# A change to a kernel

A Trainium2 kernel in raw Bass. Each change is traced through the code before it is run; then its result is given, and at the end why.

## The inputs

From the reference program:

~~~python
D_MODEL = 1024
BATCH = 1
SEQ = 256
DEPTH = 2
MIX_WIDTH = D_MODEL
GMLP_WIDTH = MIX_WIDTH // 2
N_GMLP_HEADS = 8
GMLP_HEAD_DIM = GMLP_WIDTH // N_GMLP_HEADS
CHUNK = 128
DIFF_WIDTH = MIX_WIDTH - GMLP_WIDTH
N_DIFF_HEADS = 4
DIFF_V_DIM = DIFF_WIDTH // N_DIFF_HEADS
DIFF_HEAD_DIM = DIFF_V_DIM // 2
BLOCK_Q = 128
IN_WIDTH = 2 * GMLP_WIDTH + 3 * DIFF_WIDTH
D_FF = ((8 * D_MODEL // 3 + 127) // 128) * 128
N_EXPERTS = 8
TOP_K = 2
D_FF_EXPERT = D_FF
N_DENSE = (DEPTH + 1) // 2
N_MOE = DEPTH // 2
N_MOD = 6
EPS = 1e-6
kernel_name = "hybrid_gmlp_diffattn_moe_adaln"
_drawn_inputs = setup_inputs
def setup_inputs(seed: int = 0) -> dict:
    key = jax.random.key(seed)
    ks = jax.random.split(key, 32)
    f32 = jnp.float32
    nrm = lambda k, shape, s: jax.random.normal(k, shape, f32) * s
    D = D_MODEL
    return {
        "x": nrm(ks[0], (BATCH, SEQ, D), 1.0),
        "c": nrm(ks[1], (BATCH, D), 1.0),
        "w_ada": nrm(ks[2], (DEPTH, D, N_MOD * D), 0.5 * D ** -0.5),
        "b_ada": nrm(ks[3], (DEPTH, N_MOD * D), 0.02),
        "norm1_g": 1.0 + nrm(ks[4], (DEPTH, D), 0.02),
        "norm2_g": 1.0 + nrm(ks[5], (DEPTH, D), 0.02),
        "w_in": nrm(ks[6], (DEPTH, D, IN_WIDTH), D ** -0.5),
        "w_out": nrm(ks[7], (DEPTH, MIX_WIDTH, D), MIX_WIDTH ** -0.5),
        "gmlp_vnorm_g": 1.0 + nrm(ks[8], (DEPTH, GMLP_WIDTH), 0.02),
        "gmlp_ws": nrm(ks[9], (DEPTH, N_GMLP_HEADS, CHUNK, CHUNK), CHUNK ** -0.5),
        "gmlp_bs": 1.0 + nrm(ks[10], (DEPTH, N_GMLP_HEADS, CHUNK), 0.1),
        "lam_q1": nrm(ks[11], (DEPTH, DIFF_HEAD_DIM), 0.1),
        "lam_k1": nrm(ks[12], (DEPTH, DIFF_HEAD_DIM), 0.1),
        "lam_q2": nrm(ks[13], (DEPTH, DIFF_HEAD_DIM), 0.1),
        "lam_k2": nrm(ks[14], (DEPTH, DIFF_HEAD_DIM), 0.1),
        "diff_subln_g": 1.0 + nrm(ks[15], (DEPTH, DIFF_V_DIM), 0.02),
        "ffn_w_gate": nrm(ks[16], (N_DENSE, D, D_FF), D ** -0.5),
        "ffn_w_up": nrm(ks[17], (N_DENSE, D, D_FF), D ** -0.5),
        "ffn_w_down": nrm(ks[18], (N_DENSE, D_FF, D), D_FF ** -0.5),
        "w_router": nrm(ks[19], (N_MOE, D, N_EXPERTS), D ** -0.5),
        "moe_w_gate": nrm(ks[20], (N_MOE, N_EXPERTS, D, D_FF_EXPERT), D ** -0.5),
        "moe_w_up": nrm(ks[21], (N_MOE, N_EXPERTS, D, D_FF_EXPERT), D ** -0.5),
        "moe_w_down": nrm(ks[22], (N_MOE, N_EXPERTS, D_FF_EXPERT, D), D_FF_EXPERT ** -0.5),
        "final_g": 1.0 + nrm(ks[23], (D,), 0.02),
    }
def setup_inputs(seed=0):
    import zlib
    import numpy as np
    out = dict(_drawn_inputs(seed))
    spreads = {}
    factors = {'norm1_g': 7.039,
     'norm2_g': 3.762,
     'gmlp_vnorm_g': 8.0,
     'lam_q1': 4.446,
     'lam_k1': 4.929,
     'lam_q2': 6.103,
     'lam_k2': 5.383,
     'diff_subln_g': 25.076,
     'final_g': 8.525}
    for name, (base, spread) in spreads.items():
        noise = np.random.default_rng([zlib.crc32(name.encode()), seed]).standard_normal(out[name].shape)
        drawn = base * np.exp(spread * noise) if base else spread * noise
        out[name] = __import__('jax').numpy.asarray(drawn.astype(out[name].dtype))
    for name, factor in factors.items():
        out[name] = (out[name] * factor).astype(out[name].dtype)
    return out
~~~

## The kernel

This version passes the check below. Parts that the changes do not touch are left out, as marked.

~~~python
import math
from contextlib import ExitStack
import numpy as np
import concourse.bass as bass
from concourse import mybir
from concourse.alu_op_type import AluOpType as ALU
ACT = mybir.ActivationFunctionType
AX = mybir.AxisListType
F32 = mybir.dt.float32
F32R = mybir.dt.float32r
I32 = mybir.dt.int32
U32 = mybir.dt.uint32
P = 128
D = 1024
KT = D // P
SEQ = 256
NT = SEQ // P
DEPTH = 2
GW = 512
NG = 8
GD = GW // NG
NH = 4
DV = 128
DH = 64
INW = 2 * GW + 3 * NH * DV
FF = 2816
NE = 8
FB = 256
NBLK = FF // FB
CB = 512
EPS = 1e-6
NEG = -1e30
# ... lines 33 to 53 left out
    for layer in range(DEPTH):
# ... lines 55 to 83 left out
def trunk(nc, t, out):
# ... lines 85 to 90 left out
    S_IN = [0, 0]
    S_OUT = [0, 0]
    S_IN[0] = 0
    S_OUT[0] = S_IN[0] + 4 * (INW // CB)
    S_FFN = S_OUT[0] + 4 * (D // CB)
    S_IN[1] = S_FFN + EXPERT_SPLITS
# ... lines 97 to 104 left out
    with ctx:
        at = [(nc.sbuf_base + 63) // 64 * 64]
        def sb(name, shape, dt=F32, offset=None):
            size = int(np.prod(shape[1:])) * 4
            size = (size + 31) // 32 * 32
            where = at[0] if offset is None else offset
            assert where + size <= nc.sbuf_usable_end, (name, where + size)
            h = nc.alloc_sbuf_tensor_at(name, shape, dt, offset=where)
            if offset is None:
                at[0] += size
            return h
        raw = sb("raw", [P, RING, CHUNK])
        w_hi = sb("w_hi", [P, NB, SUB], F32R)
        w_lo = sb("w_lo", [P, NB, SUB], F32R)
        mod = sb("mod", [P, 6, D])
        at_mod = at[0] - 6 * D * 4
# ... lines 121 to 130 stand in the diff
        ada_lo = sb("ada_lo", [P, CB], F32R)
        ada_acc2 = sb("ada_acc2", [P, CB], offset=at[0] - CB * 4)
        ada_acc = sb("ada_acc", [P, CB])
        ada_hi = sb("ada_hi", [P, CB], F32R)
        b_rows = sb("b_rows", [P, CB])
        silu_c = sb("silu_c", [P, KT])
        c_rows = sb("c_rows", [KT, P])
# ... lines 138 to 144 stand in the diff
        lam_exp = sb("lam_exp", [P, 2, DEPTH])
        lam = sb("lam", [P, DEPTH])
        w_route = sb("w_route", [P, KT, NE])
        base = at[0]
        hT_hi = sb("hT_hi", [P, KT, SEQ], F32R)
        hT_lo = sb("hT_lo", [P, KT, SEQ], F32R)
        z = sb("z", [P, NT, INW])
        wsT = sb("wsT", [P, NG, P])
        ws_raw = sb("ws_raw", [P, NG, P])
        at_ws = at[0] - NG * P * 4
        aT = sb("aT", [P, 3 * P], offset=at_ws)
        subln = sb("subln", [P, DV])
        gstat = sb("gstat", [P, 4 * NG * NT])
        hstat = sb("hstat", [P, 2, 16])
# ... lines 159 to 164 stand in the diff
        kT = sb("kT", [P, NH, SEQ], offset=o); o += NH * SEQ * 4
        prob = sb("prob", [P, 2, 2, 3 * P], offset=o); o += 2 * 2 * 3 * P * 4
        vsq = sb("vsq", [P, GW], offset=o); o += GW * 4
        assert o <= base + 2 * KT * SEQ * 4
        zbase = base + 2 * KT * SEQ * 4
# ... lines 170 to 189 left out
        m_acc = sb("m_acc", [P, NT, D], offset=o)
# ... lines 191 to 213 left out
        mask = sb("mask", [P, NT, NE], offset=o); o += 64
# ... lines 215 to 227 left out
            if b < NB:
                return more_lo[:, b, :] if b < 2 else more_lo2[:, :]
            return w_lo[:, (s - NB_MOE) % NB, :]
# ... lines 231 to 236 stand in the diff
            return ctx.enter_context(nc.semaphore(name))
        chunk_in = [sem(f"chunk_in{i}") for i in range(RING)]
        hi_done = sem("hi_done")
        split_done = sem("split_done")
        split_used = sem("split_used")
# ... lines 242 to 254 left out
        consts = sem("consts")
        pool_step = sem("pool_step")
# ... lines 257 to 262 left out
        ada_mm = sem("ada_mm")
# ... lines 264 to 272 left out
        z_out = sem("z_out")
        ws_mm = sem("ws_mm")
        ws_out = sem("ws_out")
        qk_mm = sem("qk_mm")
        qk_out_a = sem("qk_out_a")
        qk_out_v = sem("qk_out_v")
# ... lines 279 to 318 left out
        count_mm = sem("count_mm")
# ... lines 320 to 340 left out
        def chunk_source(c):
            kind, layer, j, half = c
# ... lines 343 to 393 left out
        def _(sp):
            sp.dma_start(c_rows[:, :], t["c"][0].rearrange("(k p) -> k p", p=P)).then_inc(first_in, 16)
            sp.wait_ge(pool_step, 1)
# ... lines 397 to 412 left out
            def load_expert(e, turn):
                for j, (kind, b) in enumerate(EXPERT):
# ... lines 415 to 419 left out
                    slot, _ = slot_count(kind, n)
                    src = expert_source(e, kind, b)
                    sp.dma_start(raw[:, slot, :].rearrange("p (k n) -> p k n", n=src.shape[2]), src)\
                      .then_inc(chunk_in[slot], 16)
            with sp.Fori(0, NE) as e:
                load_expert(e, e)
            sp.wait_ge(rounds_done, 1)
            n_turns = sp.value_load(rounds[0:1, 0:1], min_val=NE, max_val=2 * NE)
            with sp.If(n_turns > NE):
                with sp.Fori(0, NE) as e:
                    load_expert(e, e + NE)
            sp.wait_ge(out_ready, 2 * NT)
            sp.dma_start(out.rearrange("(a p) d -> p a d", p=P), h_tok[:, :, :]).then_inc(out_sent, 16)
            sp.wait_ge(out_sent, 16)
# ... lines 434 to 455 stand in the diff
            def load_gain(i):
                pool.wait_ge(gain_used, 2 * i)
                broadcast(gain[:, :], gains[i], gain_in)
            def bias(first, last):
                for i in range(first, last):
# ... lines 461 to 464 left out
                    pool.tensor_scalar(ada_bias[:, :], b_rows[:, :], ident[:, row:row + 1], 0.0, ALU.mult, ALU.add)\
                        .then_inc(bias_in, 1)
            def shift_h(i, dst, piece, quarters=(0, 2)):
                for n in quarters:
                    a, half = BY_HALF[n]
                    pool.wait_ge(h_scaled, 4 * i + n + 1)
                    cols = slice(CB * half, CB * half + CB)
                    pool.tensor_tensor(dst[:, a, cols], dst[:, a, cols], mod[:, piece, cols], ALU.add).then_inc(h_done, 1)
# ... lines 473 to 480 left out
            def v_squares(layer):
                pool.wait_ge(z_out, NT * ((INW // CB) * layer + 2))
# ... lines 483 to 501 left out
            pool.wait_ge(consts, 1)
# ... lines 503 to 539 left out
            pool.memset(m_acc[:, :, :], 0.0).then_inc(m_add, 1)
            add_to_x(3, BY_TILE, f_scaled)
        @blk.scalar
        def _(act):
            steps = [0]
            def then(ins):
                steps[0] += 1
                ins.then_inc(act_step, 1)
                act.wait_ge(act_step, steps[0])
            def split_hi(s, src, like, base=0):
                buffers = NB if s < S_MOE else NB_MOE
                if s >= NB:
                    act.wait_ge(split_used, base + (s - buffers + 1))
# ... lines 553 to 557 left out
            def wait_chunk(kind, n, base=0):
                slot, count = slot_count(kind, n)
                act.wait_ge(chunk_in[slot], base + count)
            def std_of_rows(i, junk):
                order = BY_HALF if i % 2 else BY_TILE
                for n, (a, half) in enumerate(order):
# ... lines 564 to 567 left out
                    cols = slice(CB * half, CB * half + CB)
# ... lines 569 to 582 left out
            def modulation_hi():
# ... lines 584 to 586 left out
                act.wait_ge(ada_mm, i)
# ... lines 588 to 596 left out
            act.wait_ge(consts, 5)
            for layer in range(DEPTH):
                std_of_rows(2 * layer, h_tok)
                def z_block(j):
                    act.wait_ge(split_used, S_IN[layer] + 4 * (j + 1))
                    if j == INW // CB - 1:
                        act.wait_ge(vstat_done, NT * (layer + 1))
                    for a in range(NT):
                        act.activation(z[:, a, CB * j:CB * j + CB], bank[2 * (j % 2) + a][:, :],
                                       ACT.Gelu_apprx_tanh if j < 2 else ACT.Copy).then_inc(z_out, 1)
                for j in range(INW // CB):
                    for half in range(2):
                        n = WHERE[("in", layer, j, half)]
                        wait_chunk("in", n)
                        for q in range(2):
                            split_hi(S_IN[layer] + 4 * j + 2 * half + q,
                                     raw[:, n % RING, q * SUB:(q + 1) * SUB], flat)
                            beside(3 * layer, 4 * j + 2 * half + q)
                        if half == 0 and j:
                            if BESIDE_IN[layer][j - 1]:
                                modulation_hi()
                            z_block(j - 1)
                        if half == 0 and j == INW // CB - 1:
                            act.wait_ge(vstat_done, NT * (layer + 1))
# ... lines 621 to 631 stand in the diff
                def exponentials(h):
                    st = hstat[:, h % 2, :]
                    act.wait_ge(negmax, NH * layer + h + 1)
                    for m in range(2):
                        for a in range(NT):
                            cols = slice(0, P) if a == 0 else slice(P, 3 * P)
                            act.activation(prob[:, h % 2, m, cols], bank[2 * (h % 2) + m][:, cols], ACT.Exp,
                                           bias=st[:, 4 + 2 * m + a:5 + 2 * m + a], scale=DH ** -0.5,
                                           accum_out=st[:, 8 + 2 * m + a:9 + 2 * m + a]).then_inc(exp_done, 1)
                exponentials(0)
                for h in range(NH):
                    if h + 1 < NH:
                        exponentials(h + 1)
                    act.wait_ge(at_mm, NH * layer + h + 1)
                    act.activation(aT[:, :], bank[4 + h % 2][:, 0:3 * P], ACT.Copy).then_inc(at_out, 1)
                    act.wait_ge(o_mm, NH * layer + h + 1)
                    act.activation(z[:, :, 2 * GW + DV * h:2 * GW + DV * h + DV],
                                   bank[6][:, FB * (h % 2):FB * (h % 2) + FB].rearrange("p (a n) -> p a n", a=NT),
                                   ACT.Copy).then_inc(o_out, 1)
                    for a in range(NT):
                        c0 = FB * (h % 2) + DV * a
                        act.activation(vsq[:, DV * a:DV * a + DV], bank[6][:, c0:c0 + DV], ACT.Square,
                                       accum_out=gstat[:, 32 + NH * a + h:33 + NH * a + h]).then_inc(osq_done, 1)
                act.wait_ge(osq_done, NT * NH * (layer + 1))
                act.activation(gstat[:, 40:48], gstat[:, 32:40], ACT.Sqrt, bias=eps_col[:, 0:1],
                               scale=1.0 / DV).then_inc(ostd_done, 1)
# ... lines 658 to 669 left out
                if layer == 0:
                    for b in range(NBLK + 1):
# ... lines 672 to 688 left out
                        if b < NBLK:
                            for a in range(NT):
                                if a == 0:
                                    act.wait_ge(gu_mm, b + 1)
                                else:
                                    act.wait_ge(split_used, S_FFN + split_in_block(b, 3) + 1)
# ... lines 695 to 704 left out
            act.activation(e2[:, :, :], gap[:, :, :], ACT.Exp).then_inc(gexp_done, 1)
            def gathered_hi(base):
                for half in range(2):
                    act.wait_ge(ga_mm, base * 4 + half + 1)
# ... lines 709 to 711 left out
            def expert_out_hi(turn):
                act.wait_ge(put_done, turn * 2 + 2)
                act.wait_ge(zero_mm, 1)
                act.wait_ge(split_used, turn * EXPERT_SPLITS + S_MOE)
# ... lines 716 to 726 left out
            with act.Fori(0, n_turns) as i:
                ring = i * (16 * EXPERT_CHUNKS // RING)
                splits = i * EXPERT_SPLITS
                blocks = i * NBLK
                def silu_of(b):
                    act.wait_ge(split_used, splits + (S_MOE + split_in_block(b, 3) + 1))
                    act.activation(m_silu[:, :], bank[4 + b % 2][:, 0:FB], ACT.Silu).then_inc(m_sl, 1)
                def hidden_hi(b):
                    act.wait_ge(m_tm, blocks + (b + 1))
# ... lines 736 to 767 left out
        def _(dve):
            steps = [0]
            def then(ins):
                steps[0] += 1
                ins.then_inc(dve_step, 1)
# ... lines 773 to 784 left out
            def ada_out_block():
# ... lines 786 to 789 left out
                dst = mod[:, piece, CB * half:CB * half + CB]
                src = bank[6] if i in (1, 3) else bank[7]
                dve.wait_ge(ada_mm, i + 1)
# ... lines 793 to 804 left out
                else:
                    dve.tensor_copy(dst, src[:, :]).then_inc(ada_out, 1)
            def ada_half(half, tiles=range(4)):
                i = ada_no[0]
                layer, j = ADA[i]
                acc = ada_acc2[:, :] if i < 4 and i % 2 else ada_acc[:, :]
                start = 2 if i < 4 else 0
                if half == 0 and tiles[0] == start:
                    if 2 <= i <= 4:
                        dve.wait_ge(ada_mm, i - 1)
# ... lines 815 to 819 left out
                for q in tiles:
                    k = 4 * half + q
                    first = half == 0 and q == start
                    ins = dve.scalar_tensor_tensor(
                        out=acc, in0=raw[:, n % RING, CB * q:CB * q + CB], scalar=silu_c[:, k:k + 1],
                        in1=ada_bias[:, :] if first else acc, op0=ALU.mult, op1=ALU.add)
                    if first:
                        ins.then_inc(bias_used, 1)
# ... lines 828 to 830 left out
                    else:
                        ins.then_inc(split_done, 2)
# ... lines 833 to 847 left out
            def norm(i, a_piece, b_piece, dst, quarters=range(4)):
                order = BY_HALF if a_piece is not None else BY_TILE
                for n in quarters:
# ... lines 851 to 854 left out
                    cols = slice(CB * half, CB * half + CB)
# ... lines 856 to 859 left out
                    if b_piece is not None and n % 2:
                        dve.wait_ge(h_scaled, 4 * i + n + 1)
                        dve.tensor_tensor(dst[:, a, cols], dst[:, a, cols], mod[:, b_piece, cols], ALU.add).then_inc(h_own, 1)
# ... lines 863 to 872 left out
            def scale_updates(stage, order, src, piece, ready, dst):
                for n, (a, half) in enumerate(order):
# ... lines 875 to 877 left out
                    dve.tensor_tensor(dst[:, n % 2, :], src(a, half), mod[:, piece, CB * half:CB * half + CB],
                                      ALU.mult).then_inc(ys_done, 1)
                    if n % 2:
                        dve.wait_ge(ys_done, 4 * stage + n + 1)
                        xs = x[:, a, CB * half:CB * half + CB]
                        dve.tensor_tensor(xs, xs, dst[:, 1, :], ALU.add).then_inc(x_own, 1)
            dve.wait_ge(silu_c_done, 1)
            dve.wait_ge(pool_step, 6)
            for n in range(4):
                for half in range(2):
                    ada_half(half, (2, 3))
                ada_flush()
                ada_lo_no[0] += 1
                if n == 2:
# ... lines 892 to 898 stand in the diff
                for j in range(INW // CB):
                    for half in range(2):
                        n = WHERE[("in", layer, j, half)]
                        for q in range(2):
                            split_lo(S_IN[layer] + 4 * j + 2 * half + q, taken(n, q),
# ... lines 904 to 920 left out
                        if (j, half) == (1, 1):
                            for g in range(2):
                                dve.wait_ge(ws_mm, 2 * layer + g + 1)
                                dve.tensor_tensor(wsT[:, 4 * g:4 * g + 4, :],
                                                  bank[4 + g][:, :].rearrange("p (g n) -> p g n", g=4),
                                                  upto[:, :].unsqueeze(1).to_broadcast([P, 4, P]), ALU.mult).then_inc(ws_out, 1)
# ... lines 927 to 929 left out
                        if (j, half) == (3, 1):
                            for a in range(NT):
                                dve.wait_ge(v_step, NT * layer + a + 1)
                                dve.tensor_reduce(gstat[:, NG * a:NG * a + NG],
                                                  z[:, a, 4 * CB:5 * CB].rearrange("p (g n) -> p g n", g=NG),
                                                  axis=AX.X, op=ALU.add).then_inc(vstat_done, 1)
                        if (j, half) == (INW // CB - 1, 0):
                            dve.wait_ge(vstd_done, layer + 1)
# ... lines 938 to 947 stand in the diff
                    for m in range(2):
                        for a in range(NT):
                            cols = slice(0, P) if a == 0 else slice(P, 3 * P)
                            ins = dve.reduce_max(st[:, 2 * m + a:2 * m + a + 1], bank[2 * (h % 2) + m][:, cols], AX.X)
                            if m + a == 2:
                                then(ins)
                    dve.tensor_scalar(st[:, 4:8], st[:, 0:4], -DH ** -0.5, None, ALU.mult).then_inc(negmax, 1)
                def head_maps(h):
                    st = hstat[:, h % 2, :]
                    p1, p2 = prob[:, h % 2, 0, :], prob[:, h % 2, 1, :]
                    dve.wait_ge(exp_done, 4 * (NH * layer + h + 1))
                    then(dve.reciprocal(st[:, 12:16], st[:, 8:12]))
                    then(dve.tensor_tensor(st[:, 14:16], st[:, 14:16], lam[:, layer:layer + 1].to_broadcast([P, 2]), ALU.mult))
                    parts = [slice(0, P), slice(P, 3 * P)]
                    for a in range(NT):
                        ins = dve.tensor_scalar(p2[:, parts[a]], p2[:, parts[a]], st[:, 14 + a:15 + a], None, ALU.mult)
                        if a:
                            then(ins)
                    for a in range(NT):
                        ins = dve.scalar_tensor_tensor(out=p1[:, parts[a]], in0=p1[:, parts[a]],
                                                       scalar=st[:, 12 + a:13 + a], in1=p2[:, parts[a]],
                                                       op0=ALU.mult, op1=ALU.subtract)
                    ins.then_inc(a_done, 1)
# ... lines 971 to 1011 left out
                scale_updates(2 * layer, BY_HALF, lambda a, half: bank[2 * half + a][:, :], G1,
                              lambda a, half: dve.wait_ge(split_used, S_OUT[layer] + 4 * (half + 1)), y_scaled)
                if layer == 0:
# ... lines 1015 to 1043 left out
                    scale_updates(1, BY_TILE, lambda a, half: bank[2 * a + half][:, :], G2,
                                  lambda a, half: dve.wait_ge(split_used, S_FFN + EXPERT_SPLITS), y_scaled)
# ... lines 1046 to 1059 left out
            dve.tensor_tensor(mask[:, :, :], hit[:, :, 0, :], hit[:, :, 1, :], ALU.add).then_inc(mask_done, 1)
# ... lines 1061 to 1070 left out
            dve.wait_ge(count_mm, 1)
# ... lines 1072 to 1081 left out
            def gathered_lo(base):
                for half in range(2):
                    dve.wait_ge(ga_mm, base * 4 + (2 + half + 1))
# ... lines 1085 to 1092 left out
            def expert_add(turn):
                dve.wait_ge(m_add, turn * 4 + 1)
                for half in range(2):
                    dve.wait_ge(m_sc, turn * 2 + (half + 1))
                    for a in range(NT):
                        acc = m_acc[:, a, CB * half:CB * half + CB]
                        dve.tensor_tensor(acc, acc, bank[((2, 3), (5, 7))[half][a]][:, :], ALU.add).then_inc(m_add, 1)
# ... lines 1100 to 1107 left out
            with dve.Fori(0, n_turns) as i:
                splits = i * EXPERT_SPLITS
                blocks = i * NBLK
                def gated(b):
                    dve.wait_ge(m_sl, blocks + (b + 1))
                    dve.tensor_tensor(m_act[:, :], m_silu[:, :], bank[4 + b % 2][:, FB:2 * FB], ALU.mult)\
                       .then_inc(m_ac, 1)
                def hidden_lo(b):
                    dve.wait_ge(m_th, blocks + (b + 1))
# ... lines 1117 to 1150 left out
        def _(pe):
            def three(dst, a_hi, a_lo, b_hi, b_lo, first, last):
                pe.matmul(dst, a_hi, b_hi, start=first, stop=False)
                pe.matmul(dst, a_lo, b_hi, start=False, stop=False)
                return pe.matmul(dst, a_hi, b_lo, start=False, stop=last)
            ada_no = [4]
            def ada_first(i, half):
                dst = bank[7 - i % 2][:, :]
# ... lines 1159 to 1162 left out
                for q in range(2):
                    last = pe.matmul(dst, silu_b[:, half, q, :], raw[:, n % RING, CB * q:CB * q + CB],
                                     start=(half == 0 and q == 0), stop=False)
                last.then_inc(start_read, 1)
                if half == 1:
                    pe.wait_ge(split_done, taken(n, 1))
                    acc = ada_acc2 if i % 2 else ada_acc
                    pe.matmul(dst, ones[:, :], acc[:, :], start=False, stop=True).then_inc(ada_mm, 1)
            def ada_sum():
                i = ada_no[0]
                ada_no[0] += 1
                layer, j = ADA[i]
                pe.wait_ge(ada_split, i - 3)
                pe.wait_ge(ada_out, i)
                pe.matmul(bank[7][:, :], ones_r[:, :], ada_hi[:, :], start=True, stop=False)
                pe.matmul(bank[7][:, :], ones_r[:, :], ada_lo[:, :], start=False, stop=True).then_inc(ada_mm, 1)
            def keep_warm(n, b=7):
                for _ in range(n):
                    pe.matmul(bank[b][:, :].rearrange("p (g n) -> p g n", g=4), ones_r[:, :],
                              ones_r[:, :].unsqueeze(1).to_broadcast([P, 4, P]), start=True, stop=True)
            def transposes(i, half, src, ready):
                for a in range(NT):
                    ready(a)
                    for k in range(4):
                        last = pe.transpose(tr_bank(i, half, a)[:, P * k:P * k + P], src(a, 4 * half + k), ident[:, :])
                    last.then_inc(tr_mm, 1)
# ... lines 1189 to 1194 stand in the diff
                        if j == 0 and sub in (0, 2):
# ... lines 1196 to 1201 stand in the diff
                            pe.wait_ge(mixer_in, 48 * (layer + 1))
                            for half in range(2):
                                for g in range(4):
                                    last = pe.transpose(bank[4 + half][:, P * g:P * g + P], ws_raw[:, 4 * half + g, :], ident[:, :])
                                last.then_inc(ws_mm, 1)
                        s = s0 + 4 * j + sub
                        pe.wait_ge(split_done, taken(WHERE[(kind, layer, j, sub // 2)], sub % 2))
                        if sub == 0:
                            evacuated(j)
                        for a in range(NT):
                            for kk in range(2):
                                k = 2 * sub + kk
                                cols = slice(CB * kk, CB * kk + CB)
                                last = three(bank[2 * (j % 2) + a][:, :], hT_hi[:, k, P * a:P * a + P],
# ... lines 1216 to 1222 stand in the diff
            for n in range(4):
                for half in range(2):
                    if (n, half) == (3, 1):
                        h_transposes(0, 0, 0)
                    ada_first(n, half)
            for layer in range(DEPTH):
                if layer:
                    keep_warm(WARM_NORM, 6)
                    h_transposes(3, 2, 0)
                def z_free(j):
                    if j >= 2:
# ... lines 1234 to 1246 stand in the diff
                            dst = bank[2 * (h % 2) + m]
                            cols = slice(0, P) if a == 0 else slice(P, 3 * P)
                            rows = slice(DH * m, DH * m + DH)
                            pe.matmul(dst[:, cols], qT[rows, h, P * a:P * a + P], kT[rows, h, 0:P * (a + 1)],
                                      start=(a == 0), stop=False, skip_group_check=True)
# ... lines 1252 to 1258 stand in the diff
                pe.wait_ge(qk_out_v, NT * (layer + 1))
                scores(0)
                scores(1)
                pe.wait_ge(ws_out, 2 * (layer + 1))
                pe.wait_ge(v_done, NT * (layer + 1))
                for half in range(2):
                    for g in range(4):
                        gg = 4 * half + g
                        last = pe.matmul(bank[4 + half][:, 2 * GD * g:2 * GD * g + 2 * GD].rearrange("p (a n) -> p a n", a=NT),
                                         wsT[:, gg, :], z[:, :, GW + GD * gg:GW + GD * gg + GD], start=True, stop=True)
                    last.then_inc(vm_mm, 1)
                for h in range(NH):
                    keep_warm(WARM_HEAD)
                    pe.wait_ge(a_done, NH * layer + h + 1)
                    if h < 2:
                        pe.wait_ge(ua_done, 8 * layer + 4 * (h + 1))
                    for i in range(3):
                        last = pe.transpose(bank[4 + h % 2][:, P * i:P * i + P], prob[:, h % 2, 0, P * i:P * i + P], ident[:, :])
                    last.then_inc(at_mm, 1)
                    if h + 2 < NH:
                        scores(h + 2)
                    pe.wait_ge(at_out, NH * layer + h + 1)
                    if h:
                        pe.wait_ge(osq_done, NT * (NH * layer + h))
                    v0 = 2 * GW + 2 * NH * DV + DV * h
                    dst = FB * (h % 2)
# ... lines 1285 to 1288 left out
                def mix_tile(a, k):
                    c0 = P * k if k < 4 else 2 * GW + P * (k - 4)
# ... lines 1291 to 1293 left out
                def o_transposes():
                    transposes(tr, 1, mix_tile, lambda a: pe.wait_ge(ob_done, NH * (NT * layer + a + 1)))
# ... lines 1296 to 1301 left out
                if layer == 0:
                    keep_warm(WARM_NORM, 6)
                    h_transposes(2, 1, 0)
                    for b in range(NBLK + 1):
                        for q in range(4):
                            if q == 3 and b and BESIDE_FFN[b - 1]:
                                ada_sum()
                            if b < NBLK:
# ... lines 1310 to 1327 left out
                                last.then_inc(split_used, 1)
# ... lines 1329 to 1335 left out
                        if b:
                            pe.wait_ge(fT_lo_done, b)
                            for c in range(2):
                                s = S_FFN + down_split(b - 1, c)
                                pe.wait_ge(split_done, taken(WHERE[("down", 0, b - 1, 0)], c))
                                for a in range(NT):
                                    for half in range(2):
                                        cols = slice(CB * half, CB * half + CB)
                                        last = three(bank[2 * a + half][:, :], fT_hi[:, a, P * c:P * c + P],
                                                     fT_lo[:, a, P * c:P * c + P], hi_of(s)[:, cols], lo_of(s)[:, cols],
                                                     b == 1 and c == 0, b == NBLK and c == 1)
                                last.then_inc(split_used, 1)
            for half in range(2):
                for a in range(NT):
                    wait_quarter(pe, (h_done, h_own), 3, 2 * half + a)
                    for k in range(4):
                        last = pe.transpose(bank[2 * a + half][:, P * k:P * k + P],
                                            m_htok[:, a, P * (4 * half + k):P * (4 * half + k) + P], ident[:, :])
# ... lines 1354 to 1356 left out
            for a in range(NT):
                for k in range(KT):
                    last = pe.matmul(bank[4][:, NE * a:NE * a + NE], r_hT[:, k, P * a:P * a + P], w_route[:, k, :],
                                     start=(k == 0), stop=(k == KT - 1))
            last.then_inc(logit_mm, 1)
            pe.wait_ge(mask_done, 1)
            pe.matmul(bank[4][:, 32:32 + NE], before[:, :], mask[:, 0, :], start=True, stop=True)
            pe.matmul(bank[4][:, 40:40 + NE], ones[:, :], mask[:, 0, :], start=True, stop=False)
            pe.matmul(bank[4][:, 40:40 + NE], before[:, :], mask[:, 1, :], start=False, stop=True)
            pe.matmul(bank[4][:, 64:64 + NE], ones[:, :], mask[:, 0, :], start=True, stop=False)
            pe.matmul(bank[4][:, 64:64 + NE], ones[:, :], mask[:, 1, :], start=False, stop=True).then_inc(count_mm, 1)
            def gather():
                for g, src in enumerate((htok_hi, htok_lo)):
                    for half in range(2):
                        dst = bank[(2, 3, 5, 7)[2 * g + half]]
                        for k in range(4):
                            c0 = P * (4 * half + k)
                            for a in range(NT):
                                last = pe.matmul(dst[:, P * k:P * k + P], src[:, a, c0:c0 + P], pick[:, a, :],
                                                 start=(a == 0), stop=(a == NT - 1))
                        last.then_inc(ga_mm, 1)
            def scatter(turn):
# ... lines 1379 to 1381 left out
                for half in range(2):
                    cols = slice(CB * half, CB * half + CB)
                    pe.wait_ge(m_yl, turn * 2 + (half + 1))
                    for a in range(NT):
                        dst = bank[((2, 3), (5, 7))[half][a]][:, :]
                        pe.matmul(dst, put[:, a, :], y_hi[:, cols], start=True, stop=False)
                        last = pe.matmul(dst, put[:, a, :], y_lo[:, cols], start=False, stop=True)
                    last.then_inc(m_sc, 1)
            pe.wait_ge(pick_done, 4)
            gather()
            pe.wait_ge(m_add, 1)
            for half in range(2):
                last = pe.matmul(bank[half][:, :], ones[:, :], m_acc[:, 0, 0:CB], start=True, stop=True)
            last.then_inc(zero_mm, 1)
            pe.wait_ge(rounds_done, 1)
            n_turns = pe.value_load(rounds[0:1, 0:1], min_val=NE, max_val=2 * NE)
            with pe.Fori(0, n_turns) as i:
                splits = i * EXPERT_SPLITS
                blocks = i * NBLK
                pe.wait_ge(ga_hi, i * 2 + 2)
                pe.wait_ge(ga_lo, i * 2 + 2)
                for b in range(NBLK + 1):
                    if b == 1:
                        pe.wait_ge(m_add, i * 4 + 5)
                    for q in range(4):
                        if b < NBLK:
# ... lines 1408 to 1415 left out
                            last.then_inc(split_used, 1)
                        if q == 2 and b == 0:
                            scatter(i)
                        if b and q == 1 + SILU_AFTER[min(b, NBLK - 1)]:
                            pe.wait_ge(m_ac, blocks + b)
# ... lines 1421 to 1434 left out
                    if b:
                        pe.wait_ge(m_tl, blocks + b)
                        for c in range(2):
                            s = S_MOE + down_split(b - 1, c)
                            pe.wait_ge(split_done, splits + taken(N0 + EWHERE[("down", b - 1)], c))
                            for half in range(2):
                                cols = slice(CB * half, CB * half + CB)
# ... lines 1442 to 1444 left out
                            last.then_inc(split_used, 1)
# ... lines 1446 to 1462 left out
~~~

## The check

Each version is built for the chip and then run in the instruction-level simulator with its race detector on. The run must end, and the outputs must be finite and agree with the reference within bounds. A version can fail by a data race, a semaphore race, a deadlock, NaN or inf, wrong values, a read of memory that it has not written, or a refusal by the build. The simulator fills memory that was never written with NaN and refuses most reads of bytes that still belong to an earlier tile.

## Change 1, to the kernel above

~~~diff
--- before.py
+++ after.py
@@ -121,10 +121,12 @@
         x = sb("x", [P, NT, D])
         gain = sb("gain", [P, D])
         ident = sb("ident", [P, P])
-        ones = sb("ones", [P, P])
+        ones_r = sb("ones_r", [P, P], F32R)
+        ones = sb("ones", [P, P], offset=at[0] - P * 4)
+        ident_r = sb("ident_r", [P, P], F32R)
         before = sb("before", [P, P])
         upto = sb("upto", [P, P])
-        future = sb("future", [P, P])
+        future = sb("future", [P, P], F32R)
         slot_no = sb("slot_no", [P, P])
         at_ada = at[0]
         ada_bias = sb("ada_bias", [P, CB])
@@ -138,7 +140,6 @@
         eps_col = sb("eps_col", [P, 1])
         ssq = sb("ssq", [P, 2, NT])
         mean0 = sb("mean0", [P, NT])
-        ones_r = sb("ones_r", [P, P], F32R)
         std = sb("std", [P, NT])
         rstd = sb("rstd", [P, NT])
         lam_sum = sb("lam_sum", [P, 2, DEPTH])
@@ -159,6 +160,8 @@
         vgain = sb("vgain", [P, GW], offset=at_ws + NG * P * 2)
         lam_rows = sb("lam_rows", [P, 4, DEPTH, DH], offset=base + 2 * KT * SEQ * 4 + NT * INW * 4)
         slot_int = sb("slot_int", [P, P], I32, offset=base)
+        raw_ones = sb("raw_ones", [P, P], offset=base + P * 4)
+        raw_future = sb("raw_future", [P, P], offset=base + 2 * P * 4)
         bsT = sb("bsT", [P, NG])
         o = base
         qT = sb("qT", [P, NH, SEQ], offset=o); o += NH * SEQ * 4
@@ -231,6 +234,8 @@
         bank = [ctx.enter_context(nc.psum_tensor(f"bank{i}", [P, 512], F32)) for i in range(8)]
         def wait_quarter(engine, sems, stage, n):
             engine.wait_ge(sems[n % 2], 2 * stage + n // 2 + 1)
+        def qk_bank(part, a):
+            return bank[(4, 5, 6, 2)[2 * part + a]]
         def tr_bank(i, half, a):
             return bank[2 + a] if half == 0 else bank[(0 if i == 2 else 4) + a]
         def sem(name):
@@ -434,22 +439,25 @@
         @blk.gpsimd
         def _(pool):
             pool.memset(b_rows[:, :], 0.0).then_inc(pool_step, 1)
-            pool.memset(ones[:, :], 1.0).then_inc(pool_step, 1)
+            pool.memset(raw_ones[:, :], 1.0).then_inc(pool_step, 1)
             pool.memset(ident[:, :], 0.0).then_inc(pool_step, 1)
-            pool.memset(future[:, :], 0.0).then_inc(pool_step, 1)
+            pool.memset(raw_future[:, :], 0.0).then_inc(pool_step, 1)
             pool.memset(eps_col[:, :], EPS).then_inc(pool_step, 1)
             pool.iota(slot_int[:, :], pattern=[[1, P]], base=0, channel_multiplier=0).then_inc(pool_step, 1)
             pool.wait_ge(pool_step, 6)
             pool.affine_select(out=ident[:, :], in_=ident[:, :], compare_op=ALU.not_equal, fill=1.0,
                                base=0, pattern=[[-1, P]], channel_multiplier=1).then_inc(consts, 1)
-            pool.affine_select(out=before[:, :], in_=ones[:, :], compare_op=ALU.is_gt, fill=0.0,
+            pool.affine_select(out=before[:, :], in_=raw_ones[:, :], compare_op=ALU.is_gt, fill=0.0,
                                base=0, pattern=[[1, P]], channel_multiplier=-1).then_inc(consts, 1)
-            pool.affine_select(out=upto[:, :], in_=ones[:, :], compare_op=ALU.is_ge, fill=0.0,
+            pool.affine_select(out=upto[:, :], in_=raw_ones[:, :], compare_op=ALU.is_ge, fill=0.0,
                                base=0, pattern=[[1, P]], channel_multiplier=-1).then_inc(consts, 1)
-            pool.affine_select(out=future[:, :], in_=future[:, :], compare_op=ALU.is_ge, fill=NEG,
+            pool.affine_select(out=raw_future[:, :], in_=raw_future[:, :], compare_op=ALU.is_ge, fill=NEG,
                                base=0, pattern=[[-1, P]], channel_multiplier=1).then_inc(consts, 1)
             pool.tensor_copy(slot_no[:, :], slot_int[:, :]).then_inc(consts, 1)
-            pool.tensor_copy(ones_r[:, :], ones[:, :]).then_inc(consts, 1)
+            pool.tensor_copy(ones_r[:, :], raw_ones[:, :]).then_inc(consts, 1)
+            pool.wait_ge(consts, 4)
+            pool.tensor_copy(ident_r[:, :], ident[:, :]).then_inc(consts, 1)
+            pool.tensor_copy(future[:, :], raw_future[:, :]).then_inc(consts, 1)
             def broadcast(dst, row, signal):
                 pool.dma_start(dst, row.partition_broadcast(P)).then_inc(signal, 16)
             gains = [t["norm1_g"][0], t["norm2_g"][0], t["norm1_g"][1], t["norm2_g"][1], t["final_g"]]
@@ -621,11 +629,12 @@
                             act.activation(gstat[:, 16:32], gstat[:, 0:16], ACT.Sqrt, bias=eps_col[:, 0:1],
                                            scale=1.0 / GD).then_inc(vstd_done, 1)
                 modulation_hi()
-                z_block(INW // CB - 1)
+                act.wait_ge(split_used, S_IN[layer] + 4 * (INW // CB))
                 for a in range(NT):
                     act.wait_ge(qk_mm, 4 * layer + a + 1)
-                    act.activation(qT[:, :, P * a:P * a + P], bank[a][:, :].rearrange("p (h n) -> p h n", h=NH),
+                    act.activation(qT[:, :, P * a:P * a + P], qk_bank(0, a)[:, :].rearrange("p (h n) -> p h n", h=NH),
                                    ACT.Copy).then_inc(qk_out_a, 1)
+                z_block(INW // CB - 1)
                 if layer == 0:
                     act.wait_ge(lam_dots, 1)
                     act.activation(lam_exp[:, :, :], lam_sum[:, :, :], ACT.Exp).then_inc(lam_exps, 1)
@@ -892,7 +901,7 @@
                     dve.wait_ge(ada_out, 2)
                     norm(0, SC1, SH1, h_tok, range(2))
             ada_flush()
-            dve.wait_ge(consts, 6)
+            dve.wait_ge(consts, 8)
             for layer in range(DEPTH):
                 dve.wait_ge(ada_out, ada_evac[0])
                 norm(2 * layer, SC1, SH1, h_tok, range(4) if layer else range(2, 4))
@@ -938,10 +947,11 @@
                             dve.reciprocal(gstat[:, 0:16], gstat[:, 16:32]).then_inc(vrstd_done, 1)
                 modulation_lo()
                 ada_flush()
+                dve.wait_ge(split_used, S_IN[layer] + 4 * (INW // CB))
                 for a in range(NT):
                     dve.wait_ge(qk_mm, 4 * layer + NT + a + 1)
                     dve.tensor_copy(kT[:, :, P * a:P * a + P],
-                                    bank[2 + a][:, :].rearrange("p (h n) -> p h n", h=NH)).then_inc(qk_out_v, 1)
+                                    qk_bank(1, a)[:, :].rearrange("p (h n) -> p h n", h=NH)).then_inc(qk_out_v, 1)
                 def head_max(h):
                     st = hstat[:, h % 2, :]
                     dve.wait_ge(sc_mm, NH * layer + h + 1)
@@ -1189,6 +1199,14 @@
             def h_transposes(i, norm_no, half):
                 transposes(i, half, lambda a, k: h_tok[:, a, P * k:P * k + P],
                            lambda a: wait_quarter(pe, (h_done, h_own), norm_no, 2 * half + a))
+            def qk_transposes(layer):
+                pe.wait_ge(z_out, NT * ((INW // CB) * layer + 4))
+                for part in range(2):
+                    for a in range(NT):
+                        for h in range(NH):
+                            c0 = 2 * GW + NH * DV * part + DV * h
+                            last = pe.transpose(qk_bank(part, a)[:, P * h:P * h + P], z[:, a, c0:c0 + DV], ident[:, :])
+                        last.then_inc(qk_mm, 1)
             def project(kind, layer, s0, blocks, evacuated, i, more):
                 for j in range(blocks):
                     for sub in range(4):
@@ -1196,6 +1214,8 @@
                             pe.wait_ge(tr_lo, 4 * i + 2 + sub)
                         if j == 0 and sub == 1:
                             more()
+                        if kind == "in" and sub == 3 and j == blocks - 1:
+                            qk_transposes(layer)
                         if kind == "in" and sub == 3 and j and BESIDE_IN[layer][j - 1]:
                             ada_sum()
                         if kind == "in" and sub == 2 and j == 0:
@@ -1216,7 +1236,7 @@
                                              hT_lo[:, k, P * a:P * a + P], hi_of(s)[:, cols], lo_of(s)[:, cols],
                                              k == 0, k == KT - 1)
                         last.then_inc(split_used, 1)
-            pe.wait_ge(consts, 6)
+            pe.wait_ge(consts, 8)
             pe.wait_ge(first_in, 16)
             pe.transpose(bank[6][:, 0:KT], c_rows[:, :], ident[0:KT, 0:KT]).then_inc(c_mm, 1)
             pe.wait_ge(silu_b_done, 1)
@@ -1234,13 +1254,6 @@
                         pe.wait_ge(z_out, NT * ((INW // CB) * layer + j - 1))
                 project("in", layer, S_IN[layer], INW // CB, z_free, 3 * layer, lambda: h_transposes(3 * layer, 2 * layer, 1))
                 ada_sum()
-                pe.wait_ge(z_out, NT * (INW // CB) * (layer + 1))
-                for part in range(2):
-                    for a in range(NT):
-                        for h in range(NH):
-                            c0 = 2 * GW + NH * DV * part + DV * h
-                            last = pe.transpose(bank[2 * part + a][:, P * h:P * h + P], z[:, a, c0:c0 + DV], ident[:, :])
-                        last.then_inc(qk_mm, 1)
                 def scores(h):
                     for a in range(NT):
                         for m in range(2):
@@ -1252,7 +1265,7 @@
                     for a in range(NT):
                         for m in range(2):
                             cols = slice(P * 2 * a, P * 2 * a + P)
-                            last = pe.matmul(bank[2 * (h % 2) + m][:, cols], ident[:, :], future[:, :],
+                            last = pe.matmul(bank[2 * (h % 2) + m][:, cols], ident_r[:, :], future[:, :],
                                              start=False, stop=True, skip_group_check=True)
                     last.then_inc(sc_mm, 1)
                 pe.wait_ge(qk_out_a, NT * (layer + 1))
~~~

### Trace

1. The diff, hunk by hunk.
 - Allocation: `ones_r` moves up, `ones` becomes an fp32 alias of its 512 bytes, `ident_r` is new, and `future` becomes F32R. The old `ones_r` line goes.
 - `raw_ones` and `raw_future` are laid at `base + 512` and `base + 1024`.
 - `qk_bank(part, a)` gives banks 4, 5 for q and 6, 2 for k.
 - Pool: memsets and selects use the raw tensors. Two extra copies follow a `consts` wait, so `consts` ends at 8.
 - ACT: q evacuation moves ahead of `z_block(INW // CB - 1)`, behind a `split_used` wait, and reads `qk_bank(0, a)`.
 - DVE: waits `consts` 8, then waits `split_used` before the k evacuation from `qk_bank(1, a)`.
 - PE: `qk_transposes` is called at `sub == 3` of the last block. The old block and its wait `z_out >= NT * (INW // CB) * (layer + 1)` are removed. The mask matmul uses `ident_r`.

2. Space. Before, `ones` and `ones_r` took 1024 bytes. After, `ones_r` and `ident_r` take 1024, and `ones`, `raw_ones` and `raw_future` sit at explicit offsets. Growth from `at[0]` is zero. `at[0] - P * 4` evaluated right after `ones_r` is exactly the start of `ones_r`, since 512 is a multiple of 32.

3. Who writes `ones` before its first read? Only `pool.tensor_copy(ones_r[:, :], raw_ones[:, :])`, the sixth `consts` increment. The printed readers of `ones` are PE matmuls (`ada_first`, counts, `zero_mm`), all behind `pe.wait_ge(consts, 8)`. The value 1.0 needs no rounding. Closed.

4. Do the raw tensors get overwritten while Pool reads them? They cover `base + 512` to `base + 1536`, inside `hT_hi` (8192 bytes per partition). `hT_hi` is filled from transposes, which PE issues only after `consts` 8, so both copies are finished. ACT passes at `consts` 5, but its printed work there is on `h_tok`. That closes for the printed lines.

5. Pool counting. `consts` goes: ident 1, before 2, upto 3, raw_future 4, slot_no 5, ones_r 6, ident_r 7, future 8. `pool.wait_ge(consts, 4)` covers `ident` and `raw_future`. All increments come from Pool, whose cores are each FIFO by the Trainium skill's TensorE page, and every partition is read by the core that wrote it. Closed.

6. Mask matmul legality: both operands are F32R, SBUF, [128, 128], written by copies under F32R names. The destination is fp32 PSUM, 128 columns, `start=False`. -1e30 rounded stays finite, and 0 times it is 0. After `Exp` it yields 0. Closed.

7. New transposes in time. `INW = 2560`, so there are 5 blocks, j = 0..4. q is z columns 1024..1535 (block 2), k is 1536..2047 (block 3), v is block 4. `pe.wait_ge(z_out, NT * ((INW // CB) * layer + 4))` is 8 for layer 0 and 18 for layer 1: blocks 0..3 evacuated. Data is ready.

8. Deadlock? ACT issues `z_block(3)` at (j, half) = (4, 0), after splits 16 and 17. It waits `split_used >= S_IN + 16`, given by PE's block 3. PE waits for `z_out` 8 at sub 3 of block 4, after subs 0..2. A `modulation_hi` ahead of `z_block(3)` waits `ada_mm >= i`, the preceding sum, and with printed starts at 4 that sum is issued in an earlier block or earlier phase. The `ada_sum` behind the transposes needs nothing from q or k evacuation. No cycle.

9. Banks being overwritten by the transposes. Block 4 accumulates in banks 2*(4%2)+a = 0 and 1, untouched by 4, 5, 6, 2. Bank 2 held block 3 for a = 0, released by `z_out` 8. Banks 4 and 5 held the `ws_raw` transposes, read by DVE at (1, 1). PE has already waited for `split_done` of block 4 sub 2, produced by DVE later in its FIFO than that read. Bank 6 in layer 0 last held modulation block 3, read by DVE ahead of the layer loop; the same `split_done` chain covers it. Closed.

10. qT and kT overlay `hT_hi`, which block 4 still reads at sub 3. ACT now waits `split_used >= S_IN[layer] + 20` before writing qT, and DVE has the same wait before kT. That is the last block's final increment. Closed.

11. Readers of the new banks against later writers. q in 4 and 5: PE waits `qk_out_a` before the vm matmuls. k in 6 and 2: PE waits `qk_out_v` before `scores(1)` (banks 2, 3) and before the o matmuls (bank 6). Closed.

12. What did the removed wait protect? It held PE until `z_out` 10 in layer 0, meaning block 4 had been read out of banks 0 and 1. The next writer of those banks is `scores(0)`: `dst = bank[2 * (h % 2) + m]`, so bank 0 for m = 0 and bank 1 for m = 1, first with `start=True`. Does another wait replace it? The PE path after the project call is `ada_sum()`, then `pe.wait_ge(qk_out_a, NT * (layer + 1))`, `pe.wait_ge(qk_out_v, NT * (layer + 1))`, `scores(0)`. The body of `scores` is fully printed and has no wait.

13. Is `z_block(4)` finished by `qk_out_a >= 2`? ACT's new order is: wait `split_used` 20; q copy a = 0 (`qk_out_a` 1); q copy a = 1 (`qk_out_a` 2); then `z_block(INW // CB - 1)`, which reads `bank[0]` then `bank[1]` in `activation(z[:, a, 2048:2560], bank[2 * (j % 2) + a][:, :], ...)`. The second `qk_out_a` increment precedes both reads, so the wait says nothing about them.

14. Can the other waits order it? `ada_sum` waits `ada_split >= i - 3` and `ada_out >= i`. The ACT call `modulation_hi()` is placed before the q copies, and DVE's `modulation_lo()` and `ada_flush()` read no block-4 evacuation. `qk_out_v` comes from DVE copies gated by `split_used` 20 and `qk_mm` 4, neither a product of `z_block(4)`. No path leads from ACT's reads of banks 0 and 1 to PE's writes.

15. By hand in layer 0: ACT completes q copy 1 and starts reading all 512 columns of bank 0. PE, once DVE's two k copies are in, writes columns 0..127 of bank 0 and then bank 1, followed by columns 128..383. ACT may still be in bank 0 or not yet in bank 1. The Trainium skill's PSUM page says that a TensorE write and a ScalarE read of one bank and quadrant at once raise `PSUM_COLLISION`, and that they need a semaphore guard by bank. Here v would also be read partly as scores.

16. Remaining: the v columns of z are used by PE after `at_out`, which ACT issues after `z_block(4)`, so that use is ordered. Lines 1285 to 1288 are left out and do not bear on banks 0 and 1 before `scores(0)`.

17. Weighing. Constants, aliases, counts, bank choices and the qT/kT overlay hold. The missing order between `z_block(4)` on ACT and `scores(0)` on PE, over banks 0 and 1, is met in layer 0 and exists on every schedule. Any wrong values would be a consequence of it. The forecast is a reported data race on PSUM bank 0 or 1.

Verdict before the run: it fails with a data race (chance of passing: 4 in 100).

### Result

The version read memory that it had not written, or went out of bounds.

~~~text
RuntimeError: Attempt to read data for sbuf tensor ones_57 (id: 14) accessed memory that's potentially conflicting with
  - ones_r_56 (line 112, 
~~~

## Trying a fix

A read through `ones_57` (id 14) met bytes owned by `ones_r_56`; the rest is cut. The change lays `ones` at `at[0] - P * 4`, the 512 bytes of `ones_r`, and moves the memset to `raw_ones`, so only `ones_r` writes them. Step 3 wrongly lets that write serve both names; both are read later, so neither can own the bytes alone. `ones` needs its own bytes and early memset. `ident_r` can instead take `c_rows`' 512 bytes, free after `c_mm`, without growth. `consts` 7 must then release that transpose, and 8 the mask matmul. Separately, steps 12 to 15 hold: `scores(0)` needs the `z_out` wait again. `raw_future` and `future` use separate bytes.

~~~diff
--- before.py
+++ after.py
@@ -123,6 +123,5 @@
         ident = sb("ident", [P, P])
         ones_r = sb("ones_r", [P, P], F32R)
-        ones = sb("ones", [P, P], offset=at[0] - P * 4)
-        ident_r = sb("ident_r", [P, P], F32R)
+        ones = sb("ones", [P, P])
         before = sb("before", [P, P])
         upto = sb("upto", [P, P])
@@ -138,4 +137,5 @@
         silu_c = sb("silu_c", [P, KT])
         c_rows = sb("c_rows", [KT, P])
+        ident_r = sb("ident_r", [P, P], F32R, offset=at[0] - P * 4)
         eps_col = sb("eps_col", [P, 1])
         ssq = sb("ssq", [P, 2, NT])
@@ -161,5 +161,4 @@
         lam_rows = sb("lam_rows", [P, 4, DEPTH, DH], offset=base + 2 * KT * SEQ * 4 + NT * INW * 4)
         slot_int = sb("slot_int", [P, P], I32, offset=base)
-        raw_ones = sb("raw_ones", [P, P], offset=base + P * 4)
         raw_future = sb("raw_future", [P, P], offset=base + 2 * P * 4)
         bsT = sb("bsT", [P, NG])
@@ -440,5 +439,5 @@
         def _(pool):
             pool.memset(b_rows[:, :], 0.0).then_inc(pool_step, 1)
-            pool.memset(raw_ones[:, :], 1.0).then_inc(pool_step, 1)
+            pool.memset(ones[:, :], 1.0).then_inc(pool_step, 1)
             pool.memset(ident[:, :], 0.0).then_inc(pool_step, 1)
             pool.memset(raw_future[:, :], 0.0).then_inc(pool_step, 1)
@@ -448,15 +447,16 @@
             pool.affine_select(out=ident[:, :], in_=ident[:, :], compare_op=ALU.not_equal, fill=1.0,
                                base=0, pattern=[[-1, P]], channel_multiplier=1).then_inc(consts, 1)
-            pool.affine_select(out=before[:, :], in_=raw_ones[:, :], compare_op=ALU.is_gt, fill=0.0,
+            pool.affine_select(out=before[:, :], in_=ones[:, :], compare_op=ALU.is_gt, fill=0.0,
                                base=0, pattern=[[1, P]], channel_multiplier=-1).then_inc(consts, 1)
-            pool.affine_select(out=upto[:, :], in_=raw_ones[:, :], compare_op=ALU.is_ge, fill=0.0,
+            pool.affine_select(out=upto[:, :], in_=ones[:, :], compare_op=ALU.is_ge, fill=0.0,
                                base=0, pattern=[[1, P]], channel_multiplier=-1).then_inc(consts, 1)
             pool.affine_select(out=raw_future[:, :], in_=raw_future[:, :], compare_op=ALU.is_ge, fill=NEG,
                                base=0, pattern=[[-1, P]], channel_multiplier=1).then_inc(consts, 1)
             pool.tensor_copy(slot_no[:, :], slot_int[:, :]).then_inc(consts, 1)
-            pool.tensor_copy(ones_r[:, :], raw_ones[:, :]).then_inc(consts, 1)
+            pool.tensor_copy(ones_r[:, :], ones[:, :]).then_inc(consts, 1)
             pool.wait_ge(consts, 4)
+            pool.tensor_copy(future[:, :], raw_future[:, :]).then_inc(consts, 1)
+            pool.wait_ge(c_mm, 1)
             pool.tensor_copy(ident_r[:, :], ident[:, :]).then_inc(consts, 1)
-            pool.tensor_copy(future[:, :], raw_future[:, :]).then_inc(consts, 1)
             def broadcast(dst, row, signal):
                 pool.dma_start(dst, row.partition_broadcast(P)).then_inc(signal, 16)
@@ -1237,5 +1237,5 @@
                                              k == 0, k == KT - 1)
                         last.then_inc(split_used, 1)
-            pe.wait_ge(consts, 8)
+            pe.wait_ge(consts, 7)
             pe.wait_ge(first_in, 16)
             pe.transpose(bank[6][:, 0:KT], c_rows[:, :], ident[0:KT, 0:KT]).then_inc(c_mm, 1)
@@ -1269,4 +1269,6 @@
                                              start=False, stop=True, skip_group_check=True)
                     last.then_inc(sc_mm, 1)
+                pe.wait_ge(consts, 8)
+                pe.wait_ge(z_out, NT * (INW // CB) * (layer + 1))
                 pe.wait_ge(qk_out_a, NT * (layer + 1))
                 pe.wait_ge(qk_out_v, NT * (layer + 1))
~~~

`ones` and `ones_r` now each have a writer and bytes, with no allocation growth. Pool reaches `c_mm` after `consts` 7, which lets PE issue the transpose, so the new wait closes no cycle. The restored `z_out` wait, 10 then 20, keeps `scores(0)` behind ACT's reads of banks 0 and 1, while the transposes stay early. The remaining risk is a left-out use of `c_rows` or its bytes, or another fault hidden behind the first; a pass is likely. Chance of passing: 79 in 100.

The patched version passed the check.

The run confirms the patch as a whole: `ones` has its own bytes and early memset, and the patched version, not run on a chip, passes. It does not prove the restored `z_out` wait alone. That `c_rows` has no use after `c_mm` the try took over left-out lines; the run met no refused read there. The patch cures both faults. In it, Pool's later work waits for `c_mm`.

## Why change 1 failed

The deciding rule is the check's own: it refuses most reads of bytes that still belong to another tensor, and semaphore order does not matter to it. Before the change, `ones` and `ones_r` had separate bytes, each written under its own name. By the code, a chip would read 1.0 at the printed readers of `ones`, ordered by `pe.wait_ge(consts, 8)`, so to those reads only the checker objects (not run on a chip). The message as printed does not name the instruction that read, and left-out lines may hold other readers.

For the second fault, a PSUM bank may be rewritten in a quadrant that another engine reads only after that engine's last read there is ordered ahead of the write.

The trace in hindsight. Step 3 went wrong. It assumed that a write under one name serves a read under an alias, and closed on order and on the value 1.0. Step 17 then repeated that the aliases hold, and so its forecast, a reported data race on PSUM bank 0 or 1, named the wrong failure.

Steps 12 to 15 found a separate fault, which holds by the code. No run shows it, since the read of `ones` stops the failing version first. The patched version closes it with `pe.wait_ge(z_out, NT * (INW // CB) * (layer + 1))` before `scores(0)`, while `qk_transposes` stays at its early place. Had the fault been reached, the Trainium skill's PSUM page makes simultaneous access to one bank and quadrant harmful on a chip.

To carry over. When a change lays a second name over a buffer, check that the last write to the bytes before each read was made under the name that is read; right bytes and right semaphores do not satisfy a checker that tracks owners. Rank faults by where the run first meets them.
